# A change to a kernel

A Trainium2 kernel in Tile for eight cores. Each change is traced through the code before it is run; then its result is given, and at the end why.

## The inputs

From the reference program:

~~~python
D_MODEL = 1024
BATCH = 1
SEQ = 1024
DEPTH = 1
DEC_BATCH = 1
DEC_SEQ = 512
PAST_LEN = 128
MIX_WIDTH = D_MODEL
MLA_HEADS = 8
QK_NOPE = 64
QK_ROPE = 32
V_HEAD = 64
MLA_WIDTH = MLA_HEADS * V_HEAD
Q_LORA = 256
KV_LORA = 256
FNET_GROUPS = 4
FNET_WIDTH = MIX_WIDTH - MLA_WIDTH
FNET_GROUP_DIM = FNET_WIDTH // FNET_GROUPS
IN_COLS = Q_LORA + KV_LORA + QK_ROPE + FNET_WIDTH
D_FF = 2816
CONV_W = 3
ROPE_THETA = 10000.0
RMS_EPS = 1e-6
Q_BLOCK = 128
ATTN_SCALE = 1.0 / math.sqrt(QK_NOPE + QK_ROPE)
kernel_name = "hybrid_mla_fnet_convffn_encoder"
_drawn_inputs = setup_float32
def setup_float32(seed: int = 0) -> dict:
    key = jax.random.key(0)
    ks = jax.random.split(key, 20)
    f32 = jnp.float32
    def nrm(k, shape, fan_in):
        return jax.random.normal(k, shape, f32) * (fan_in ** -0.5)
    def gain(k, dim):
        return 1.0 + 0.02 * jax.random.normal(k, (DEPTH, dim), f32)
    return {
        "x_prompt": jax.random.normal(ks[0], (BATCH, SEQ, D_MODEL), f32),
        "x_sample": jax.random.normal(ks[1], (DEC_BATCH, DEC_SEQ, D_MODEL), f32),
        "g_pre_mix": gain(ks[2], D_MODEL),
        "w_in": nrm(ks[3], (DEPTH, D_MODEL, IN_COLS), D_MODEL),
        "g_q": gain(ks[4], Q_LORA),
        "w_uq": nrm(ks[5], (DEPTH, Q_LORA, MLA_HEADS * (QK_NOPE + QK_ROPE)), Q_LORA),
        "g_kv": gain(ks[6], KV_LORA),
        "w_ukv": nrm(ks[7], (DEPTH, KV_LORA, MLA_HEADS * (QK_NOPE + V_HEAD)), KV_LORA),
        "w_fnet": nrm(ks[8], (DEPTH, FNET_GROUPS, FNET_GROUP_DIM, FNET_GROUP_DIM), FNET_GROUP_DIM),
        "w_out": nrm(ks[9], (DEPTH, MIX_WIDTH, D_MODEL), MIX_WIDTH),
        "g_post_mix": gain(ks[10], D_MODEL),
        "g_pre_ffn": gain(ks[11], D_MODEL),
        "w_gate": nrm(ks[12], (DEPTH, D_MODEL, D_FF), D_MODEL),
        "w_up": nrm(ks[13], (DEPTH, D_MODEL, D_FF), D_MODEL),
        "conv_w": nrm(ks[14], (DEPTH, CONV_W, D_FF), CONV_W),
        "conv_b": 0.01 * jax.random.normal(ks[15], (DEPTH, D_FF), f32),
        "w_down": nrm(ks[16], (DEPTH, D_FF, D_MODEL), D_FF),
        "g_post_ffn": gain(ks[17], D_MODEL),
    }
def setup_float32(seed=0):
    import zlib
    import numpy as np
    out = dict(_drawn_inputs(seed))
    spreads = {}
    factors = {'g_pre_mix': 3.33,
     'g_q': 8.0,
     'g_kv': 8.0,
     'g_post_mix': 3.536,
     'g_pre_ffn': 3.388,
     'conv_b': 22.834,
     'g_post_ffn': 17.762}
    for name, (base, spread) in spreads.items():
        noise = np.random.default_rng([zlib.crc32(name.encode()), seed]).standard_normal(out[name].shape)
        drawn = base * np.exp(spread * noise) if base else spread * noise
        out[name] = __import__('jax').numpy.asarray(drawn.astype(out[name].dtype))
    for name, factor in factors.items():
        out[name] = (out[name] * factor).astype(out[name].dtype)
    return out
def setup_inputs():
    return {k: jnp.asarray(v).astype(jnp.bfloat16) for k, v in setup_float32(0).items()}
~~~

## The kernel

This version passes the check below. Parts that the changes do not touch are left out, as marked.

~~~python
import math
import ml_dtypes
import numpy as np
import concourse.bass as bass
from concourse import mybir
BF = mybir.dt.bfloat16
FH = mybir.dt.float16
F32 = mybir.dt.float32
ALU = mybir.AluOpType
AF = mybir.ActivationFunctionType
AX = mybir.AxisListType
ALL = ("core_a", "core_b", "hbm")
GROUPS = [list(range(8))]
EPS = 1e-6
NF = 22
MSCALE = 256.0
def input_shard_spec():
    return {
        "x_prompt": (None, ALL, None),
        "x_sample": (None, ALL, None),
    }
def _tables():
# ... lines 23 to 51 left out
def kernel(tc, ins, outs):
# ... lines 53 to 60 left out
    V, S, G, T, Y = nc.vector, nc.scalar, nc.gpsimd, nc.tensor, nc.sync
    x_p, x_s = ins["x_prompt"][0], ins["x_sample"][0]
    w_in, w_out = ins["w_in"][0], ins["w_out"][0]
    SYNC = mybir.DependencyInfo(mybir.DependencyClass.Sync, mybir.DependencyReason.DATA)
    def after(a, b):
        tc.add_manual_dep(a.ins, b.ins.name, SYNC, reason="gate")
    PEE, ACE, DVE = mybir.EngineType.PE, mybir.EngineType.Activation, mybir.EngineType.DVE
    with (
        tc.sbuf_pool(name="keep", bufs=1) as keep,
        tc.psum_pool(name="ps", bufs=1) as pp,
    ):
        def b1(name):
            return pp.tile([128, 512], F32, name=name, tag="b1", bufs=3)
        def b2(name):
            return pp.tile([128, 1024], F32, name=name, tag="b2", bufs=2)
        def bo(name):
            return pp.tile([128, 512], F32, name=name, tag="po", bufs=1)
        xr = keep.tile([128, 3, 512], BF, name="xr")
        gT = keep.tile([128, 108], F32, name="gT")
        gpm2 = keep.tile([128, 512], BF, name="gpm2")
        gpf2 = keep.tile([128, 512], BF, name="gpf2")
        cs = keep.tile([128, 384], FH, name="cs")
        pr = keep.tile([128, 128], F32, name="pr")
        eps = keep.tile([128, 1], F32, name="eps")
        ident = cs[:, 0:128]
        T9 = keep.tile([128, 9, 192], FH, name="T9")
        fT = keep.tile([128, 4, 192], FH, name="fT")
        x1 = keep.tile([128, 3, 512], F32, name="x1")
        h2 = keep.tile([128, 8, 196], FH, name="h2")
        hsend = keep.tile([128, 32], FH, name="hsend")
        hall = keep.tile([128, 10, 32], FH, name="hall")
        act = keep.tile([128, NF, 194], BF, name="act")
        wo = keep.tile([128, 8, 1024], BF, name="wo")
        wup = keep.tile([128, 8, 2816], BF, name="wup")
        scr = keep.tile([128, 1024], BF, name="scr")
        st = keep.tile([128, 32], F32, name="st")
        wz = keep.tile([128, 512], BF, name="wz")
        def rstd(dst, ssq, n, p=128):
            S.activation(dst, ssq, AF.Ln, scale=1.0 / n, bias=eps[0:p, :])
            S.activation(dst, dst, AF.Exp, scale=-0.5)
        def warm(n):
            d = bo("warm")
            for _ in range(n):
                T.matmul(d[:], wz[:, 0:128], wz[:], start=True, stop=True)
        with tc.sbuf_pool(name="early", bufs=1) as ea:
            xp = ea.tile([128, 1024], BF, name="xp")
            xs = ea.tile([64, 1024], BF, name="xs")
            win = ea.tile([128, 8, 1056], BF, name="win")
            gr = ea.tile([108, 128], BF, name="gr")
            wkr = ea.tile([128, 8, 64], BF, name="wkr")
            hT = ea.tile([128, 8, 192], FH, name="hT")
            lat = ea.tile([128, 4, 192], FH, name="lat")
            src = ea.tile([128, 8, 512], FH, name="src")
            rall = ea.tile([128, 8, 512], FH, name="rall")
            ub = ea.tile([128, 768], FH, name="ub")
            uall = ea.tile([128, 8, 768], FH, name="uall")
            tpt = ea.tile([128, 8, 256], FH, name="tpt")
            tst = ea.tile([128, 8, 128], FH, name="tst")
            rpo = ea.tile([128, 192], FH, name="rpo")
            wqn = wup[:, 0:2, 2048:2816]
            wq = ea.tile([128, 2, 8, 128], BF, name="wq")
            wkv = ea.tile([128, 2, 8, 128], BF, name="wkv")
            wf = ea.tile([128, 4, 128], BF, name="wf")
            M12 = ea.tile([128, 2, 512], FH, name="M12")
            qs = ea.tile([128, 512], FH, name="qs")
            ks = ea.tile([128, 512], FH, name="ks")
            va = ea.tile([128, 12, 65], FH, name="va")
            ones = ea.tile([128, 128], BF, name="ones")
            asrc = ea.tile([64, 8, 192], FH, name="asrc")
            GH = ea.tile([128, 4, 384], FH, name="GH")
            sq = scr[:, 0:768].rearrange("p (a t) -> p a t", a=4)
            rsb = ea.tile([128, 2, 192], F32, name="rsb")
            xnp = ea.tile([128, 1024], FH, name="xnp")
            xns = ea.tile([64, 1024], FH, name="xns")
            idb = ea.tile([128, 128], BF, name="idb")
            gatet = ea.tile([128, 8], FH, name="gatet")
            rtk = ea.tile([128, 2, 192], FH, name="rtk")
            rtq = ea.tile([128, 8, 192], FH, name="rtq")
# ... lines 139 to 153 left out
            Y.dma_start(out=win[:, :, 256:544], in_=w3[:, :, 256:544])
            Y.dma_start(out=win[:, :, 0:256], in_=w3[:, :, 0:256])
            Y.dma_start(out=wkv[:].rearrange("p c h n -> p c (h n)"), in_=ins["w_ukv"][0].rearrange("(c p) n -> p c n", p=128))
            Y.dma_start(out=wqn, in_=ins["w_uq"][0].rearrange("(c p) n -> p c n", p=128))
# ... lines 158 to 160 left out
            Y.dma_start(out=wf[:], in_=ins["w_fnet"][0].rearrange("g l d -> l g d"))
            Y.dma_start(out=wo[:, 0:3, :], in_=w_out.rearrange("(k p) n -> p k n", p=128)[:, 0:3, :])
            two = lambda t, a, b: t[a:b, :].rearrange("p (u c) -> p u c", u=2)[:, :, 0:384].rearrange("p u (h t) -> p u h t", h=2)
            uh = lambda a: a.rearrange("p (u h) t -> p u h t", u=2)
            with tc.manual_schedule(engines={PEE, ACE, DVE}):
# ... lines 166 to 201 left out
                for c in range(2):
                    G.tensor_copy(wq[:, c, :, 0:96], wqv[:, c, :, :])
                    G.tensor_copy(wq[:, c, :, 96:112], wqv[:, c, :, 80:96])
                    G.tensor_copy(wq[:, c, :, 112:128], wqv[:, c, :, 64:80])
                lps = {}
                def lat_mm(w):
                    lps[w] = b2("pl")
                    for i in range(2):
                        for k in range(8):
                            T.matmul(lps[w][:, i * 192 : i * 192 + 192], win[:, k, (2 * w + i) * 128 : (2 * w + i) * 128 + 128],
                                     hT[:, k, :], start=k == 0, stop=k == 7)
                    S.activation(sq[:, 2 * w : 2 * w + 2, :], lps[w][:, 0:384].rearrange("p (i t) -> p i t", i=2), AF.Square)
                def lat_norm(w):
                    ms = bo("ms")
                    for i in range(2):
                        T.matmul(ms[:, 0:192], ones[:], sq[:, 2 * w + i, :], start=i == 0, stop=i == 1)
                    rstd(rsb[:, w, :], ms[:, 0:192], 1)
                    for i in range(2):
                        V.scalar_tensor_tensor(lat[:, 2 * w + i, :], lps[w][:, i * 192 : i * 192 + 192],
                                               gT[:, 8 + 2 * w + i : 9 + 2 * w + i], rsb[:, w, :], ALU.mult, ALU.mult)
                def k_mm(hh):
                    pkk = b2("pkk")
                    for h in range(4):
                        o = (h // 2) * 512 + (h % 2) * 192
                        for c in range(2):
                            T.matmul(pkk[0:64, o : o + 192], wkv[:, c, hh * 4 + h, 0:64], lat[:, 2 + c, :], start=c == 0, stop=c == 1)
                    S.activation(uh(src[0:64, hh * 4 : hh * 4 + 4, 192:384]), two(pkk, 0, 64), AF.Copy)
                lat_mm(1)
# ... lines 230 to 233 left out
                pk = b1("pkr")
                for k in range(8):
                    T.matmul(pk[64:128, 0:192], wkr[:, k, :], hT[:, k, :], start=k == 0, stop=k == 7)
                lat_norm(1)
# ... lines 238 to 240 left out
                lat_mm(0)
                k_mm(0)
                lat_norm(0)
                k_mm(1)
                pvp, pvs = b1("pvp"), b1("pvs")
                for c in range(2):
                    T.matmul(pvp[:].rearrange("p (h d) -> p h d", h=8), lat[:, 2 + c, 0:128], wkv[:, c, :, 64:128], start=c == 0, stop=c == 1)
                V.tensor_copy(src[:, :, 384:448], pvp[:].rearrange("p (h d) -> p h d", h=8))
                for hh in range(4):
                    pq = b2("pq")
                    for h in range(2):
                        for c in range(2):
                            T.matmul(pq[0:64, h * 192 : h * 192 + 192], wq[:, c, hh * 2 + h, 0:64], lat[:, c, :], start=c == 0, stop=c == 1)
                            T.matmul(pq[64:128, 512 + h * 192 : 704 + h * 192], wq[:, c, hh * 2 + h, 64:128], lat[:, c, :], start=c == 0, stop=c == 1)
# ... lines 255 to 261 left out
                    if hh == 0:
                        for c in range(2):
                            for h in range(2):
                                T.matmul(pvs[h * 64 : h * 64 + 64, :].rearrange("p (h d) -> p h d", h=8), lat[:, 2 + c, 128:192],
                                         wkv[:, c, :, 64:128], start=c == 0, stop=c == 1)
                    if hh == 2:
                        S.activation(src[:, :, 448:512], pvs[:].rearrange("p (h d) -> p h d", h=8), AF.Copy)
# ... lines 269 to 282 left out
                for i in range(2):
                    pm = b1("pm12")
                    T.matmul(pm[:], cs[:, 128 + i * 128 : 256 + i * 128], wf[:].rearrange("l g d -> l (g d)"), start=True, stop=True)
                    S.activation(M12[:, i, :], pm[:], AF.Copy)
# ... lines 287 to 301 left out
            after(Y.dma_start(out=wo[:, 3:8, :], in_=w_out.rearrange("(k p) n -> p k n", p=128)[:, 3:8, :]), gate1)
# ... lines 303 to 309 left out
            for c in range(4):
                after(Y.dma_start(out=wup[:, :, c * 256 : c * 256 + 256], in_=wup3[:, :, c * 256 : c * 256 + 256]), gate1)
            mx = ea.tile([128, 12], F32, name="mx")
            mh = ea.tile([128, 12], FH, name="mh")
            rc = ea.tile([128, 12], F32, name="rc")
            pTs, atk = {}, {}
            def pass1(ch, qt):
                j = ch * 4 + qt
                if ch < 2:
                    s1 = b2("s1")
                    for h in range(2):
                        T.matmul(s1[:, h * 512 : h * 512 + 512].rearrange("p (r t) -> p r t", r=4), rall[0:96, j, 0:128],
                                 rall[0:96, h * 4 : h * 4 + 4, 192:320], start=True, stop=True)
                else:
                    s1 = b1("s1s")
                    T.matmul(s1[:], qs[0:96, qt * 128 : qt * 128 + 128], ks[0:96, :], start=True, stop=True)
                V.reduce_max(mx[:, j : j + 1], s1[:], AX.X)
            def maxrow(ch):
                j = ch * 4
                V.tensor_scalar(mh[:, j : j + 4], mx[:, j : j + 4], -1.0 / MSCALE, None, ALU.mult)
                pr96 = bo("pr96")
                for qt in range(4):
                    T.matmul(pr96[96:97, qt * 128 : qt * 128 + 128], mh[:, j + qt : j + qt + 1], ident, start=True, stop=True, tile_position=(0, 96))
                if ch < 2:
                    S.activation(rall[96:97, 4 * ch : 4 * ch + 4, 0:128], pr96[96:97, :].rearrange("p (r t) -> p r t", r=4), AF.Copy)
                else:
                    S.activation(qs[96:97, :], pr96[96:97, :], AF.Copy)
            def pass2(ch, kt):
                if kt == 0:
                    pTs[ch] = ea.tile([128, 8, 512], FH, name="pT", bufs=2)
                pT = pTs[ch]
                s2 = b1("s2")
                if ch < 2:
                    T.matmul(s2[:].rearrange("p (r t) -> p r t", r=4), rall[0:97, kt, 192:320], rall[0:97, 4 * ch : 4 * ch + 4, 0:128],
                             start=True, stop=True)
                else:
                    T.matmul(s2[:], ks[0:97, kt * 128 : kt * 128 + 128], qs[0:97, :], start=True, stop=True)
                S.activation(pT[:, kt, :], s2[:], AF.Exp, scale=1.0 / math.sqrt(96.0))
            def pv(ch):
                kn = 8 if ch < 2 else 4
                po = bo("po")
                for qt in range(4):
                    for kt in range(kn):
                        T.matmul(po[:, qt * 65 : qt * 65 + 65], pTs[ch][:, kt, qt * 128 : qt * 128 + 128],
                                 va[:, (8 if ch == 2 else 0) + kt, :], start=kt == 0, stop=kt == kn - 1)
                pov = po[:, 0:260].rearrange("p (q d) -> p q d", d=65)
                rcv = rc[:, ch * 4 : ch * 4 + 4].unsqueeze(2)
                V.reciprocal(rcv, pov[:, :, 64:65])
                atk[ch] = ea.tile([128, 4, 64], FH, name="atk", bufs=2)
                V.tensor_tensor(atk[ch][:], pov[:, :, 0:64], rcv.to_broadcast([128, 4, 64]), ALU.mult)
            def tr(ch):
                pt = bo("pt")
                ptv = pt[0:64, 0:256].bitcast(FH)
                for qt in range(4):
                    T.transpose(ptv[:, qt * 128 : qt * 128 + 128], atk[ch][:, qt, :], ident)
                if ch < 2:
                    V.tensor_copy(asrc[:, 4 * ch : 4 * ch + 4, 0:128], ptv.rearrange("p (r t) -> p r t", r=4))
                else:
                    V.tensor_copy(asrc[:, :, 128:192], ptv.rearrange("p (r t) -> p r t", r=8))
            pgs = {}
            def fnet_a(g, part):
                if part == 0:
                    pgs[g] = b2("pg")
                v = pgs[g][:].rearrange("p (b c) -> p b c", b=2)[:, :, 0:384].rearrange("p b (a t) -> p b a t", a=2)
                if part < 2:
                    gg = g + 2 * part
                    for r in range(8):
                        T.matmul(v[:, part, :, 0:128], uall[:, r, gg * 128 : gg * 128 + 128], tpt[:, r, :].rearrange("p (a t) -> p a t", a=2),
                                 start=r == 0, stop=r == 7)
                else:
                    for r in range(8):
                        for h in range(2):
                            T.matmul(v[:, h, :, 128:192], uall[h * 64 : h * 64 + 64, r, 512 + g * 128 : 640 + g * 128],
                                     tst[h * 64 : h * 64 + 64, r, :].rearrange("p (a t) -> p a t", a=2), start=r == 0, stop=r == 7)
                    for h in range(2):
                        (V.tensor_copy if h else lambda o, i: S.activation(o, i, AF.Copy))(
                            GH[:, g + 2 * h, :], pgs[g][:, h * 512 : h * 512 + 384])
            def fnet_b(g2):
                pf = b1("pf")
                for gg in range(2):
                    g = g2 * 2 + gg
                    for i in range(2):
                        T.matmul(pf[:, gg * 192 : gg * 192 + 192], M12[:, i, g * 128 : g * 128 + 128], GH[:, g, i * 192 : i * 192 + 192],
                                 start=i == 0, stop=i == 1)
                V.tensor_copy(fT[:, 2 * g2 : 2 * g2 + 2, :], pf[:, 0:384].rearrange("p (a t) -> p a t", a=2))
            def a2a(c, d):
                with tc.collective(replica_groups=GROUPS, shared_outs=[T9[0:64, 1:9, c:d], T9[64:128, 0:8, c:d]], sems=1) as cc:
                    (rv,) = cc.sems
                    i1 = cc.remote_dma_broadcast_einops(T9[0:64, 1:9, c:d], asrc[:, :, c:d], remote_sem=rv, rearrange="R p S f -> S p R f")
                    i2 = cc.remote_dma_broadcast_einops(T9[64:128, 0:8, c:d], asrc[:, :, c:d], remote_sem=rv, rearrange="R p S f -> S p R f")
                    cc.wait_inc(rv, i1 + i2, acquire=[T9[:, :, c:d]])
            with tc.manual_schedule(engines={PEE, ACE, DVE}):
                for qt in range(4):
                    pass1(0, qt)
                pass1(1, 0)
                maxrow(0)
                pass1(1, 1)
                pass2(0, 0)
                pass2(0, 1)
                pass1(1, 2)
                pass2(0, 2)
                pass2(0, 3)
                pass1(1, 3)
                pass2(0, 4)
                pass2(0, 5)
                pass2(0, 6)
                maxrow(1)
                pass2(0, 7)
                pass1(2, 0)
                pass2(1, 0)
                pass2(1, 1)
                pass1(2, 1)
                pv(0)
                pass2(1, 2)
                pass1(2, 2)
                pass2(1, 3)
                fnet_a(0, 0)
                pass2(1, 4)
                pass1(2, 3)
                pass2(1, 5)
                tr(0)
                maxrow(2)
                pass2(1, 6)
                fnet_a(0, 1)
                pass2(1, 7)
                pass2(2, 0)
                fnet_a(0, 2)
                pass2(2, 1)
                pv(1)
                pass2(2, 2)
                pass2(2, 3)
                fnet_a(1, 0)
                tr(1)
                pv(2)
                fnet_a(1, 1)
                tr(2)
                fnet_a(1, 2)
                for g2 in range(2):
                    fnet_b(g2)
            a2a(0, 128)
            a2a(128, 192)
            gate2 = G.tensor_copy(gatet[:, 1:2], T9[:, 4, 128:129])
            for c in range(4, 11):
                after(Y.dma_start(out=wup[:, :, c * 256 : c * 256 + 256], in_=wup3[:, :, c * 256 : c * 256 + 256]), gate2)
            for h in range(2):
                after(Y.dma_start(out=gpf2[h * 64 : h * 64 + 64, :], in_=gf[0:1, h * 512 : h * 512 + 512].to_broadcast([64, 512])), gate2)
        with tc.sbuf_pool(name="late", bufs=1, reuse_waits="tile") as la:
            wga = la.tile([128, 8, 2816], BF, name="wga")
            wga3 = ins["w_gate"][0].rearrange("(k p) n -> p k n", p=128)
            for c in range(11):
                Y.dma_start(out=wga[:, :, c * 256 : c * 256 + 256], in_=wga3[:, :, c * 256 : c * 256 + 256])
            wd = la.tile([128, NF, 1024], BF, name="wd")
            wd3 = ins["w_down"][0].rearrange("(f p) n -> p f n", p=128)
            for f in range(0, NF, 2):
                Y.dma_start(out=wd[:, f : f + 2, :], in_=wd3[:, f : f + 2, :])
# ... lines 465 to 467 left out
            gpre = gT[:, 12:20]
            def sq_sum(src, c, p2):
                S.activation(scr[:, 0:512], src, AF.Square, accum_out=st[:, c : c + 1])
                T.matmul(p2, pr[:], st[:, c : c + 1], start=True, stop=True)
            def scale_by(src, gain, c, xres, dst, a=0, b=512):
                tmp = la.tile([128, 512], F32, name="tmp", bufs=2)
                V.scalar_tensor_tensor(tmp[:, a:b], src[:, a:b], st[:, c : c + 1], gain[:, a:b], ALU.mult, ALU.mult)
                V.tensor_tensor(dst[:, a:b], tmp[:, a:b], xres[:, a:b], ALU.add)
            pms, sbs, hns = {}, {}, {}
            def mix(g, k0, k1):
                if k0 == 0:
                    pms[g] = b1("pm")
                for k in range(k0, k1):
                    for h in range(2):
                        T.matmul(pms[g][h * 64 : h * 64 + 64, :], lh(k, g * 64, g * 64 + 64), wo[:, k, h * 512 : h * 512 + 512],
                                 start=k == 0, stop=k == 7)
            def sA(g):
                if g == 0:
                    sbs["a"] = bo("sba")
                sq_sum(pms[g][:], 2 + 4 * g, sbs["a"][:, g : g + 1])
            def rA(g):
                rstd(st[:, 3 + 4 * g : 4 + 4 * g], sbs["a"][:, g : g + 1], 1024)
            def resid(g):
                scale_by(pms[g][:], gpm2[:], 3 + 4 * g, xr[:, g, :], x1[:, g, :])
            def sB(g):
                sq_sum(x1[:, g, :], 4 + 4 * g, sbs["a"][:, 4 + g : 5 + g])
            def rB(g):
                rstd(st[:, 5 + 4 * g : 6 + 4 * g], sbs["a"][:, 4 + g : 5 + g], 1024)
            def hnorm(g):
                hns[g] = la.tile([128, 512], FH, name="hn", bufs=2)
                V.tensor_scalar(hns[g][:], x1[:, g, :], st[:, 5 + 4 * g : 6 + 4 * g], None, ALU.mult)
            def trans(g):
                if g == 0:
                    sbs["t"] = b2("sbt")
                tv = sbs["t"][:].bitcast(FH)[:, g * 512 : g * 512 + 512].rearrange("p (j h t) -> p j h t", j=4, h=2)
                for j in range(4):
                    T.transpose(tv[:, j].rearrange("p h t -> p (h t)"), hns[g][:, j * 128 : j * 128 + 128], ident)
                V.tensor_tensor(h2[:, :, H0[g] : H0[g] + 64].rearrange("p (h j) t -> p j h t", h=2), tv,
                                gpre.rearrange("p (h j) -> p j h", h=2).unsqueeze(3).to_broadcast([128, 4, 2, 64]), ALU.mult)
            pus2 = {}
            def up(g, f0, f1):
                for f in range(f0, f1):
                    if f % 8 == 0:
                        pus2[g] = b1("pu2")
                    for k in range(8):
                        T.matmul(pus2[g][:, (f % 8) * 64 : (f % 8) * 64 + 64], wup[:, k, f * 128 : f * 128 + 128], h2[:, k, H0[g] : H0[g] + 64],
                                 start=k == 0, stop=k == 7)
                    if f % 8 == 7 or f == NF - 1:
                        fa = f - f % 8
                        pus2["last"] = S.activation(act[:, fa : f + 1, A0[g] : A0[g] + 64], pus2[g][:, 0 : (f + 1 - fa) * 64].rearrange("p (f t) -> p f t", t=64), AF.Copy)
            with tc.manual_schedule(engines={PEE, ACE, DVE}):
                mix(0, 0, 8)
                mix(1, 0, 4)
                sA(0)
                rA(0)
                resid(0)
                mix(1, 4, 8)
                mix(2, 0, 3)
                sA(1)
                rA(1)
                mix(2, 3, 6)
                sB(0)
                rB(0)
                resid(1)
                hnorm(0)
                mix(2, 6, 8)
                sA(2)
                rA(2)
# ... lines 536 to 538 left out
                hnorm(1)
                resid(2)
                up(0, 0, 4)
                trans(1)
                sB(2)
                rB(2)
                up(0, 4, 8)
                hnorm(2)
                pl = S.preload_act_table_set("gelu_apprx_tanh_and_others")
                up(0, 8, 10)
                trans(2)
                up(0, 10, NF)
                up(1, 0, NF)
                up(2, 0, NF)
            hs = hsend[:].rearrange("p (k e) -> p k e", e=4)
# ... lines 554 to 567 left out
            def gate_a(f):
                pg2 = b1("pg2")
                for k in range(8):
                    T.matmul(pg2[:, 0:196], wga[:, k, f * 128 : f * 128 + 128], h2[:, k, :], start=k == 0, stop=k == 7)
                cv = cvs[f] = la.tile([128, 194], F32, name="cv", bufs=3)
                S.activation(cv[:], pg2[:, 1:195], AF.Identity, scale=cw(1, f), bias=cb(f))
                V.scalar_tensor_tensor(cv[:], pg2[:, 0:194], cw(0, f), cv[:], ALU.mult, ALU.add)
                V.scalar_tensor_tensor(cv[:], pg2[:, 2:196], cw(2, f), cv[:], ALU.mult, ALU.add)
            def gate_b(f):
                ge = la.tile([128, 194], BF, name="ge", bufs=3)
                S.activation(ge[:], cvs[f][:], AF.Gelu_apprx_tanh)
                V.tensor_tensor(act[:, f, :], ge[:], act[:, f, :], ALU.mult)
            with tc.manual_schedule(engines={PEE, ACE, DVE}):
# ... lines 581 to 586 left out
                for g in range(3):
                    pd = b2("pd")
                    for f in range(NF):
                        for h in range(2):
                            T.matmul(pd[h * 64 : h * 64 + 64, 0:512], act[:, f, A0[g] : A0[g] + 64], wd[:, f, h * 512 : h * 512 + 512],
                                     start=f == 0, stop=f == NF - 1)
                    yb = la.tile([128, 2, 256], BF, name="yb", bufs=3)
# ... lines 594 to 597 left out
                    for i in range(2):
                        scale_by(pd[:, 0:512], gpf2[:], c + 1, x1[:, g, :], yb[:].rearrange("p c n -> p (c n)"), i * 256, i * 256 + 256)
# ... lines 600 to 606 left out
~~~

## The check

Each version is built for the chip and then run in the instruction-level simulator with its race detector on. The run must end, and the outputs must be finite and agree with the reference within bounds. A version can fail by a data race, a semaphore race, a deadlock, NaN or inf, wrong values, a read of memory that it has not written, or a refusal by the build. The simulator fills memory that was never written with NaN and refuses most reads of bytes that still belong to an earlier tile. Tile gives a tile its slot at its first write; tiles of one tag take their slots in the order in which the code first writes them, while other ready work may be reordered; a deadlock over slots is found when the kernel is built. The race detector takes semaphore waits and drains, with what follows from them, as order. Queue order serves between TensorE's matmuls and transposes, except in the row-tile case below; on another engine it does not order a compute instruction's write after an earlier compute instruction's read, whatever the distance. It also counts as data races, when nothing orders them, two engines on one PSUM bank and 32-partition quadrant, reads included; two matmuls from different row tiles of one tiling mode into one bank and quadrant; and two Pool instructions in which different Q7 cores both read or both write the same 16 partitions, the cores being counted from each operand's start partition. A wait on an engine's compute instruction covers its earlier compute instructions. Most reads of SBUF or PSUM bytes last written under another tensor's name are refused, padding included.

## Change 1, to the kernel above

~~~diff
--- before.py
+++ after.py
@@ -118,7 +118,7 @@
             tst = ea.tile([128, 8, 128], FH, name="tst")
             rpo = ea.tile([128, 192], FH, name="rpo")
             wqn = wup[:, 0:2, 2048:2816]
-            wq = ea.tile([128, 2, 8, 128], BF, name="wq")
+            wqr = ea.tile([128, 2, 8, 64], BF, name="wqr")
             wkv = ea.tile([128, 2, 8, 128], BF, name="wkv")
             wf = ea.tile([128, 4, 128], BF, name="wf")
             M12 = ea.tile([128, 2, 512], FH, name="M12")
@@ -151,15 +151,12 @@
                     G.dma_start(out=rpo[64:128, 128:192], in_=d_rope[:, bass.ds(pid * 64, 64)])
             G.dma_start(out=gr[off : off + 66, :], in_=ins["conv_w"][0].rearrange("j (r c) -> (j r) c", c=128))
             offs["conv_w"] = off
-            Y.dma_start(out=win[:, :, 256:544], in_=w3[:, :, 256:544])
-            Y.dma_start(out=win[:, :, 0:256], in_=w3[:, :, 0:256])
+            Y.dma_start(out=win[:, :, 0:544], in_=w3[:, :, 0:544])
+            Y.dma_start(out=wqn, in_=ins["w_uq"][0].rearrange("(c p) n -> p c n", p=128))
             Y.dma_start(out=wkv[:].rearrange("p c h n -> p c (h n)"), in_=ins["w_ukv"][0].rearrange("(c p) n -> p c n", p=128))
-            Y.dma_start(out=wqn, in_=ins["w_uq"][0].rearrange("(c p) n -> p c n", p=128))
             Y.dma_start(out=win[:, :, 544:1056], in_=w3[:, :, 544:1056])
             Y.dma_start(out=tpt[:].rearrange("p r k -> p (r k)"), in_=d_tp[bass.ds(pid * 128, 128), :])
             Y.dma_start(out=tst[:].rearrange("p r k -> p (r k)"), in_=d_ts[bass.ds(pid * 128, 128), :])
-            Y.dma_start(out=wf[:], in_=ins["w_fnet"][0].rearrange("g l d -> l g d"))
-            Y.dma_start(out=wo[:, 0:3, :], in_=w_out.rearrange("(k p) n -> p k n", p=128)[:, 0:3, :])
             two = lambda t, a, b: t[a:b, :].rearrange("p (u c) -> p u c", u=2)[:, :, 0:384].rearrange("p u (h t) -> p u h t", h=2)
             uh = lambda a: a.rearrange("p (u h) t -> p u h t", u=2)
             with tc.manual_schedule(engines={PEE, ACE, DVE}):
@@ -200,17 +197,18 @@
                 G.tensor_copy(wkr[:, :, 48:64], win[:, :, 512:528])
                 wqv = wqn.rearrange("p c (h n) -> p c h n", h=8)
                 for c in range(2):
-                    G.tensor_copy(wq[:, c, :, 0:96], wqv[:, c, :, :])
-                    G.tensor_copy(wq[:, c, :, 96:112], wqv[:, c, :, 80:96])
-                    G.tensor_copy(wq[:, c, :, 112:128], wqv[:, c, :, 64:80])
+                    G.tensor_copy(wqr[:, c, :, 0:32], wqv[:, c, :, 64:96])
+                    G.tensor_copy(wqr[:, c, :, 32:48], wqv[:, c, :, 80:96])
+                    G.tensor_copy(wqr[:, c, :, 48:64], wqv[:, c, :, 64:80])
                 lps = {}
-                def lat_mm(w):
-                    lps[w] = b2("pl")
-                    for i in range(2):
-                        for k in range(8):
-                            T.matmul(lps[w][:, i * 192 : i * 192 + 192], win[:, k, (2 * w + i) * 128 : (2 * w + i) * 128 + 128],
-                                     hT[:, k, :], start=k == 0, stop=k == 7)
-                    S.activation(sq[:, 2 * w : 2 * w + 2, :], lps[w][:, 0:384].rearrange("p (i t) -> p i t", i=2), AF.Square)
+                def lat_mm(w, i):
+                    if i == 0:
+                        lps[w] = b2("pl")
+                    for k in range(8):
+                        T.matmul(lps[w][:, i * 192 : i * 192 + 192], win[:, k, (2 * w + i) * 128 : (2 * w + i) * 128 + 128],
+                                 hT[:, k, :], start=k == 0, stop=k == 7)
+                    if i == 1:
+                        S.activation(sq[:, 2 * w : 2 * w + 2, :], lps[w][:, 0:384].rearrange("p (i t) -> p i t", i=2), AF.Square)
                 def lat_norm(w):
                     ms = bo("ms")
                     for i in range(2):
@@ -226,32 +224,28 @@
                         for c in range(2):
                             T.matmul(pkk[0:64, o : o + 192], wkv[:, c, hh * 4 + h, 0:64], lat[:, 2 + c, :], start=c == 0, stop=c == 1)
                     S.activation(uh(src[0:64, hh * 4 : hh * 4 + 4, 192:384]), two(pkk, 0, 64), AF.Copy)
-                lat_mm(1)
                 gps1 = b1("gps1")
                 gps1b = gps1[:].bitcast(BF)
                 T.transpose(gps1b[:, 0:12], gr[0:12, :], idb[0:12, 0:12])
                 V.tensor_copy(gT[:, 8:12], gps1b[:, 8:12])
+                lat_mm(0, 0)
+                lat_mm(0, 1)
+                lat_mm(1, 0)
+                lat_norm(0)
+                lat_mm(1, 1)
                 pk = b1("pkr")
                 for k in range(8):
                     T.matmul(pk[64:128, 0:192], wkr[:, k, :], hT[:, k, :], start=k == 0, stop=k == 7)
-                lat_norm(1)
                 V.tensor_tensor(rtk[64:128, 0, :], pk[64:128, 0:192], rpo[64:128, :], ALU.mult)
                 V.tensor_tensor(rtk[64:96, 1, :], rtk[64:96, 0, :], rtk[96:128, 0, :], ALU.add)
                 G.tensor_copy(src[64:96, :, 192:384], rtk[64:96, 1, :].unsqueeze(1).to_broadcast([32, 8, 192]))
-                lat_mm(0)
-                k_mm(0)
-                lat_norm(0)
-                k_mm(1)
-                pvp, pvs = b1("pvp"), b1("pvs")
-                for c in range(2):
-                    T.matmul(pvp[:].rearrange("p (h d) -> p h d", h=8), lat[:, 2 + c, 0:128], wkv[:, c, :, 64:128], start=c == 0, stop=c == 1)
-                V.tensor_copy(src[:, :, 384:448], pvp[:].rearrange("p (h d) -> p h d", h=8))
-                for hh in range(4):
+                def q_mm(hh):
                     pq = b2("pq")
                     for h in range(2):
                         for c in range(2):
-                            T.matmul(pq[0:64, h * 192 : h * 192 + 192], wq[:, c, hh * 2 + h, 0:64], lat[:, c, :], start=c == 0, stop=c == 1)
-                            T.matmul(pq[64:128, 512 + h * 192 : 704 + h * 192], wq[:, c, hh * 2 + h, 64:128], lat[:, c, :], start=c == 0, stop=c == 1)
+                            hd = hh * 2 + h
+                            T.matmul(pq[0:64, h * 192 : h * 192 + 192], wqv[:, c, hd, 0:64], lat[:, c, :], start=c == 0, stop=c == 1)
+                            T.matmul(pq[64:128, 512 + h * 192 : 704 + h * 192], wqr[:, c, hd, :], lat[:, c, :], start=c == 0, stop=c == 1)
                     sl = slice(hh * 2, hh * 2 + 2)
                     S.activation(src[0:64, sl, 0:192], pq[0:64, 0:384].rearrange("p (h t) -> p h t", h=2), AF.Copy)
                     V.tensor_tensor(rtq[64:128, sl, :], pq[64:128, 512:896].rearrange("p (h t) -> p h t", h=2),
@@ -259,13 +253,22 @@
                     if hh % 2:
                         s4 = slice(hh * 2 - 2, hh * 2 + 2)
                         V.tensor_tensor(src[64:96, s4, 0:192], rtq[64:96, s4, :], rtq[96:128, s4, :], ALU.add)
-                    if hh == 0:
-                        for c in range(2):
-                            for h in range(2):
-                                T.matmul(pvs[h * 64 : h * 64 + 64, :].rearrange("p (h d) -> p h d", h=8), lat[:, 2 + c, 128:192],
-                                         wkv[:, c, :, 64:128], start=c == 0, stop=c == 1)
-                    if hh == 2:
-                        S.activation(src[:, :, 448:512], pvs[:].rearrange("p (h d) -> p h d", h=8), AF.Copy)
+                lat_norm(1)
+                q_mm(0)
+                pvp, pvs = b1("pvp"), b1("pvs")
+                for c in range(2):
+                    T.matmul(pvp[:].rearrange("p (h d) -> p h d", h=8), lat[:, 2 + c, 0:128], wkv[:, c, :, 64:128], start=c == 0, stop=c == 1)
+                k_mm(0)
+                for c in range(2):
+                    for h in range(2):
+                        T.matmul(pvs[h * 64 : h * 64 + 64, :].rearrange("p (h d) -> p h d", h=8), lat[:, 2 + c, 128:192],
+                                 wkv[:, c, :, 64:128], start=c == 0, stop=c == 1)
+                V.tensor_copy(src[:, :, 384:448], pvp[:].rearrange("p (h d) -> p h d", h=8))
+                q_mm(1)
+                S.activation(src[:, :, 448:512], pvs[:].rearrange("p (h d) -> p h d", h=8), AF.Copy)
+                q_mm(2)
+                k_mm(1)
+                q_mm(3)
                 pu = b1("pu")
                 pus = b1("pus")
                 for k in range(8):
@@ -280,10 +283,6 @@
                 gps2b = gps2[:].bitcast(BF)
                 T.transpose(gps2b[:, 0:108], gr[:], idb[0:108, 0:108])
                 V.tensor_copy(gT[:, 12:108], gps2b[:, 12:108])
-                for i in range(2):
-                    pm = b1("pm12")
-                    T.matmul(pm[:], cs[:, 128 + i * 128 : 256 + i * 128], wf[:].rearrange("l g d -> l (g d)"), start=True, stop=True)
-                    S.activation(M12[:, i, :], pm[:], AF.Copy)
                 warm(6)
             with tc.collective(replica_groups=GROUPS, shared_outs=[rall[:], uall[:]], sems=2) as cc:
                 ra, rb = cc.sems
@@ -299,7 +298,9 @@
                 cc.wait_inc(rb, i2, acquire=[uall[:]])
             gate1 = G.tensor_copy(gatet[:, 0:1], uall[:, 7, 0:1])
             wup3 = ins["w_up"][0].rearrange("(k p) n -> p k n", p=128)
-            after(Y.dma_start(out=wo[:, 3:8, :], in_=w_out.rearrange("(k p) n -> p k n", p=128)[:, 3:8, :]), gate1)
+            after(Y.dma_start(out=wf[:], in_=ins["w_fnet"][0].rearrange("g l d -> l g d")), gate1)
+            for k in range(2):
+                after(Y.dma_start(out=wo[:, 4 * k : 4 * k + 4, :], in_=w_out.rearrange("(k p) n -> p k n", p=128)[:, 4 * k : 4 * k + 4, :]), gate1)
             gm = ins["g_post_mix"]
             gf = ins["g_post_ffn"]
             after(Y.dma_start(out=pr[:], in_=d_pair[:, :]), gate1)
@@ -307,7 +308,7 @@
                 after(Y.dma_start(out=xr[h * 64 : h * 64 + 64, 0:2, :], in_=x_p[:, h * 512 : h * 512 + 512].rearrange("(g t) n -> t g n", t=64)), gate1)
                 after(Y.dma_start(out=xr[h * 64 : h * 64 + 64, 2, :], in_=x_s[:, h * 512 : h * 512 + 512]), gate1)
                 after(Y.dma_start(out=gpm2[h * 64 : h * 64 + 64, :], in_=gm[0:1, h * 512 : h * 512 + 512].to_broadcast([64, 512])), gate1)
-            for c in range(4):
+            for c in range(2):
                 after(Y.dma_start(out=wup[:, :, c * 256 : c * 256 + 256], in_=wup3[:, :, c * 256 : c * 256 + 256]), gate1)
             mx = ea.tile([128, 12], F32, name="mx")
             mh = ea.tile([128, 12], FH, name="mh")
@@ -324,9 +325,16 @@
                     s1 = b1("s1s")
                     T.matmul(s1[:], qs[0:96, qt * 128 : qt * 128 + 128], ks[0:96, :], start=True, stop=True)
                 V.reduce_max(mx[:, j : j + 1], s1[:], AX.X)
+            def m12():
+                for i in range(2):
+                    pm = b1("pm12")
+                    T.matmul(pm[:], cs[:, 128 + i * 128 : 256 + i * 128], wf[:].rearrange("l g d -> l (g d)"), start=True, stop=True)
+                    S.activation(M12[:, i, :], pm[:], AF.Copy)
+            def mhs(ch):
+                j = ch * 4
+                V.tensor_scalar(mh[:, j : j + 4], mx[:, j : j + 4], -1.0 / MSCALE, None, ALU.mult)
             def maxrow(ch):
                 j = ch * 4
-                V.tensor_scalar(mh[:, j : j + 4], mx[:, j : j + 4], -1.0 / MSCALE, None, ALU.mult)
                 pr96 = bo("pr96")
                 for qt in range(4):
                     T.matmul(pr96[96:97, qt * 128 : qt * 128 + 128], mh[:, j + qt : j + qt + 1], ident, start=True, stop=True, tile_position=(0, 96))
@@ -334,6 +342,16 @@
                     S.activation(rall[96:97, 4 * ch : 4 * ch + 4, 0:128], pr96[96:97, :].rearrange("p (r t) -> p r t", r=4), AF.Copy)
                 else:
                     S.activation(qs[96:97, :], pr96[96:97, :], AF.Copy)
+            s2s = {}
+            def pass2s_mm(i):
+                s2s[i] = b2("s2s")
+                for j in range(2):
+                    kt = 2 * i + j
+                    T.matmul(s2s[i][:, j * 512 : j * 512 + 512], ks[0:97, kt * 128 : kt * 128 + 128], qs[0:97, :], start=True, stop=True)
+            def pass2s_exp(i):
+                if i == 0:
+                    pTs[2] = ea.tile([128, 8, 512], FH, name="pT", bufs=2)
+                S.activation(pTs[2][:, 2 * i : 2 * i + 2, :].rearrange("p k q -> p (k q)"), s2s[i][:], AF.Exp, scale=1.0 / math.sqrt(96.0))
             def pass2(ch, kt):
                 if kt == 0:
                     pTs[ch] = ea.tile([128, 8, 512], FH, name="pT", bufs=2)
@@ -398,70 +416,6 @@
                     i1 = cc.remote_dma_broadcast_einops(T9[0:64, 1:9, c:d], asrc[:, :, c:d], remote_sem=rv, rearrange="R p S f -> S p R f")
                     i2 = cc.remote_dma_broadcast_einops(T9[64:128, 0:8, c:d], asrc[:, :, c:d], remote_sem=rv, rearrange="R p S f -> S p R f")
                     cc.wait_inc(rv, i1 + i2, acquire=[T9[:, :, c:d]])
-            with tc.manual_schedule(engines={PEE, ACE, DVE}):
-                for qt in range(4):
-                    pass1(0, qt)
-                pass1(1, 0)
-                maxrow(0)
-                pass1(1, 1)
-                pass2(0, 0)
-                pass2(0, 1)
-                pass1(1, 2)
-                pass2(0, 2)
-                pass2(0, 3)
-                pass1(1, 3)
-                pass2(0, 4)
-                pass2(0, 5)
-                pass2(0, 6)
-                maxrow(1)
-                pass2(0, 7)
-                pass1(2, 0)
-                pass2(1, 0)
-                pass2(1, 1)
-                pass1(2, 1)
-                pv(0)
-                pass2(1, 2)
-                pass1(2, 2)
-                pass2(1, 3)
-                fnet_a(0, 0)
-                pass2(1, 4)
-                pass1(2, 3)
-                pass2(1, 5)
-                tr(0)
-                maxrow(2)
-                pass2(1, 6)
-                fnet_a(0, 1)
-                pass2(1, 7)
-                pass2(2, 0)
-                fnet_a(0, 2)
-                pass2(2, 1)
-                pv(1)
-                pass2(2, 2)
-                pass2(2, 3)
-                fnet_a(1, 0)
-                tr(1)
-                pv(2)
-                fnet_a(1, 1)
-                tr(2)
-                fnet_a(1, 2)
-                for g2 in range(2):
-                    fnet_b(g2)
-            a2a(0, 128)
-            a2a(128, 192)
-            gate2 = G.tensor_copy(gatet[:, 1:2], T9[:, 4, 128:129])
-            for c in range(4, 11):
-                after(Y.dma_start(out=wup[:, :, c * 256 : c * 256 + 256], in_=wup3[:, :, c * 256 : c * 256 + 256]), gate2)
-            for h in range(2):
-                after(Y.dma_start(out=gpf2[h * 64 : h * 64 + 64, :], in_=gf[0:1, h * 512 : h * 512 + 512].to_broadcast([64, 512])), gate2)
-        with tc.sbuf_pool(name="late", bufs=1, reuse_waits="tile") as la:
-            wga = la.tile([128, 8, 2816], BF, name="wga")
-            wga3 = ins["w_gate"][0].rearrange("(k p) n -> p k n", p=128)
-            for c in range(11):
-                Y.dma_start(out=wga[:, :, c * 256 : c * 256 + 256], in_=wga3[:, :, c * 256 : c * 256 + 256])
-            wd = la.tile([128, NF, 1024], BF, name="wd")
-            wd3 = ins["w_down"][0].rearrange("(f p) n -> p f n", p=128)
-            for f in range(0, NF, 2):
-                Y.dma_start(out=wd[:, f : f + 2, :], in_=wd3[:, f : f + 2, :])
             lh = lambda k, a, b: T9[:, 2 * k + 1, a:b] if k < 4 else fT[:, k - 4, a:b]
             A0 = (0, 64, 130)
             H0 = (1, 65, 131)
@@ -470,7 +424,7 @@
                 S.activation(scr[:, 0:512], src, AF.Square, accum_out=st[:, c : c + 1])
                 T.matmul(p2, pr[:], st[:, c : c + 1], start=True, stop=True)
             def scale_by(src, gain, c, xres, dst, a=0, b=512):
-                tmp = la.tile([128, 512], F32, name="tmp", bufs=2)
+                tmp = ea.tile([128, 512], F32, name="tmp", bufs=2)
                 V.scalar_tensor_tensor(tmp[:, a:b], src[:, a:b], st[:, c : c + 1], gain[:, a:b], ALU.mult, ALU.mult)
                 V.tensor_tensor(dst[:, a:b], tmp[:, a:b], xres[:, a:b], ALU.add)
             pms, sbs, hns = {}, {}, {}
@@ -483,7 +437,8 @@
                                  start=k == 0, stop=k == 7)
             def sA(g):
                 if g == 0:
-                    sbs["a"] = bo("sba")
+                    sbs["t"] = b2("sbt")
+                    sbs["a"] = sbs["t"][:, 896:928]
                 sq_sum(pms[g][:], 2 + 4 * g, sbs["a"][:, g : g + 1])
             def rA(g):
                 rstd(st[:, 3 + 4 * g : 4 + 4 * g], sbs["a"][:, g : g + 1], 1024)
@@ -494,11 +449,9 @@
             def rB(g):
                 rstd(st[:, 5 + 4 * g : 6 + 4 * g], sbs["a"][:, 4 + g : 5 + g], 1024)
             def hnorm(g):
-                hns[g] = la.tile([128, 512], FH, name="hn", bufs=2)
+                hns[g] = ea.tile([128, 512], FH, name="hn", bufs=2)
                 V.tensor_scalar(hns[g][:], x1[:, g, :], st[:, 5 + 4 * g : 6 + 4 * g], None, ALU.mult)
             def trans(g):
-                if g == 0:
-                    sbs["t"] = b2("sbt")
                 tv = sbs["t"][:].bitcast(FH)[:, g * 512 : g * 512 + 512].rearrange("p (j h t) -> p j h t", j=4, h=2)
                 for j in range(4):
                     T.transpose(tv[:, j].rearrange("p h t -> p (h t)"), hns[g][:, j * 128 : j * 128 + 128], ident)
@@ -516,40 +469,119 @@
                         fa = f - f % 8
                         pus2["last"] = S.activation(act[:, fa : f + 1, A0[g] : A0[g] + 64], pus2[g][:, 0 : (f + 1 - fa) * 64].rearrange("p (f t) -> p f t", t=64), AF.Copy)
             with tc.manual_schedule(engines={PEE, ACE, DVE}):
+                pass1(0, 0)
+                pass1(0, 1)
+                warm(3)
+                pass1(0, 2)
+                warm(2)
+                pass1(0, 3)
+                warm(2)
+                mhs(0)
+                pass1(1, 0)
+                maxrow(0)
+                pass1(1, 1)
+                pass2(0, 0)
+                pass2(0, 1)
+                pass1(1, 2)
+                pass2(0, 2)
+                pass2(0, 3)
+                pass1(1, 3)
+                pass2(0, 4)
+                pass2(0, 5)
+                mhs(1)
+                pass1(2, 0)
+                pass2(0, 6)
+                maxrow(1)
+                pass2(0, 7)
+                pass1(2, 1)
+                pass2(1, 0)
+                pass2(1, 1)
+                pv(0)
+                pass2(1, 2)
+                pass1(2, 2)
+                pass2(1, 3)
+                pass1(2, 3)
+                pass2(1, 4)
+                mhs(2)
+                tr(0)
+                pass2(1, 5)
+                fnet_a(0, 0)
+                pass2(1, 6)
+                pass2(1, 7)
+                maxrow(2)
+                fnet_a(0, 1)
+                pv(1)
+                fnet_a(0, 2)
+                fnet_a(1, 0)
+                tr(1)
+                a2a(0, 128)
+                gate2 = G.tensor_copy(gatet[:, 1:2], T9[:, 4, 0:1])
+                fnet_a(1, 1)
+                fnet_a(1, 2)
+                m12()
+                fnet_b(0)
+                fnet_b(1)
                 mix(0, 0, 8)
+                pass2s_mm(0)
                 mix(1, 0, 4)
                 sA(0)
                 rA(0)
+                pass2s_exp(0)
                 resid(0)
                 mix(1, 4, 8)
-                mix(2, 0, 3)
                 sA(1)
                 rA(1)
-                mix(2, 3, 6)
+                pass2s_mm(1)
                 sB(0)
                 rB(0)
+                pass2s_exp(1)
                 resid(1)
                 hnorm(0)
-                mix(2, 6, 8)
-                sA(2)
-                rA(2)
+                warm(2)
                 trans(0)
                 sB(1)
                 rB(1)
+                pv(2)
                 hnorm(1)
-                resid(2)
-                up(0, 0, 4)
+                up(0, 0, 3)
+                tr(2)
+                a2a(128, 192)
+                up(0, 3, 4)
                 trans(1)
-                sB(2)
-                rB(2)
                 up(0, 4, 8)
-                hnorm(2)
+                for f0, f1 in ((0, 8), (8, 16)):
+                    up(1, f0, f1)
+                    up(0, f0 + 8, min(f0 + 16, NF))
+                    if f0 == 0:
+                        mix(2, 0, 8)
+                        sA(2)
+                        rA(2)
+                        resid(2)
+                    else:
+                        sB(2)
+                        rB(2)
+                        hnorm(2)
                 pl = S.preload_act_table_set("gelu_apprx_tanh_and_others")
-                up(0, 8, 10)
                 trans(2)
-                up(0, 10, NF)
-                up(1, 0, NF)
+                up(1, 16, NF)
                 up(2, 0, NF)
+            wups = []
+            for c in range(2, 11):
+                wups.append(Y.dma_start(out=wup[:, :, c * 256 : c * 256 + 256], in_=wup3[:, :, c * 256 : c * 256 + 256]))
+                after(wups[-1], wups[-4] if len(wups) > 3 else gate2)
+            for h in range(2):
+                after(Y.dma_start(out=gpf2[h * 64 : h * 64 + 64, :], in_=gf[0:1, h * 512 : h * 512 + 512].to_broadcast([64, 512])), wups[-2])
+        with tc.sbuf_pool(name="late", bufs=1, reuse_waits="tile") as la:
+            wga = la.tile([128, 8, 2816], BF, name="wga")
+            wga3 = ins["w_gate"][0].rearrange("(k p) n -> p k n", p=128)
+            for c in range(11):
+                wups.append(Y.dma_start(out=wga[:, :, c * 256 : c * 256 + 256], in_=wga3[:, :, c * 256 : c * 256 + 256]))
+                after(wups[-1], wups[-4])
+            wd = la.tile([128, NF, 1024], BF, name="wd")
+            wd3 = ins["w_down"][0].rearrange("(f p) n -> p f n", p=128)
+            for f in range(0, NF, 2):
+                wups.append(Y.dma_start(out=wd[:, f : f + 2, :], in_=wd3[:, f : f + 2, :]))
+                after(wups[-1], wups[-4])
             hs = hsend[:].rearrange("p (k e) -> p k e", e=4)
             for e, c in enumerate((1, 128, 131, 194)):
                 G.tensor_copy(hs[:, :, e : e + 1], h2[:, :, c : c + 1])
@@ -576,7 +608,7 @@
             def gate_b(f):
                 ge = la.tile([128, 194], BF, name="ge", bufs=3)
                 S.activation(ge[:], cvs[f][:], AF.Gelu_apprx_tanh)
-                V.tensor_tensor(act[:, f, :], ge[:], act[:, f, :], ALU.mult)
+                G.tensor_tensor(act[:, f, :], ge[:], act[:, f, :], ALU.mult)
             with tc.manual_schedule(engines={PEE, ACE, DVE}):
                 for f in range(NF):
                     gate_a(f)
@@ -584,19 +616,26 @@
                         gate_b(f - 1)
                 gate_b(NF - 1)
                 S.preload_act_table_set("natural_log_exp_and_others")
-                for g in range(3):
-                    pd = b2("pd")
-                    for f in range(NF):
+                pds = {}
+                def down(g, f0, f1):
+                    if f0 == 0:
+                        pds[g] = b2("pd")
+                    for f in range(f0, f1):
                         for h in range(2):
-                            T.matmul(pd[h * 64 : h * 64 + 64, 0:512], act[:, f, A0[g] : A0[g] + 64], wd[:, f, h * 512 : h * 512 + 512],
+                            T.matmul(pds[g][h * 64 : h * 64 + 64, 0:512], act[:, f, A0[g] : A0[g] + 64], wd[:, f, h * 512 : h * 512 + 512],
                                      start=f == 0, stop=f == NF - 1)
+                def finish(g):
+                    pd = pds[g]
+                    tmp = la.tile([128, 512], F32, name="tmp", bufs=2)
                     yb = la.tile([128, 2, 256], BF, name="yb", bufs=3)
                     c = 14 + 2 * g
                     sq_sum(pd[:, 0:512], c, pd[:, 512:513])
                     rstd(st[:, c + 1 : c + 2], pd[:, 512:513], 1024)
                     ya = wup[:].rearrange("p k n -> p (k n)")[:, g * 4096 : g * 4096 + 4096].rearrange("p (c r n) -> p c r n", r=8, c=2)
                     for i in range(2):
-                        scale_by(pd[:, 0:512], gpf2[:], c + 1, x1[:, g, :], yb[:].rearrange("p c n -> p (c n)"), i * 256, i * 256 + 256)
+                        n = slice(i * 256, i * 256 + 256)
+                        V.scalar_tensor_tensor(tmp[:, n], pd[:, n], st[:, c + 1 : c + 2], gpf2[:, n], ALU.mult, ALU.mult)
+                        V.tensor_tensor(yb[:, i, :], tmp[:, n], x1[:, g, n], ALU.add)
                     with tc.collective(replica_groups=GROUPS, shared_outs=[ya], sems=2) as cc:
                         incs = [cc.remote_dma_broadcast_einops(ya[:, i], yb[:, i, :], remote_sem=cc.sems[i], repeat="R p f -> S p R f") for i in range(2)]
                         for i in range(2):
@@ -604,3 +643,11 @@
                             for h in range(2):
                                 a0 = h * 512 + i * 256
                                 Y.dma_start(out=(o0[g] if g < 2 else o1)[:, :, a0 : a0 + 256], in_=ya[h * 64 : h * 64 + 64, i])
+                down(0, 0, NF)
+                down(1, 0, 8)
+                finish(0)
+                down(1, 8, NF)
+                down(2, 0, 8)
+                finish(1)
+                down(2, 8, NF)
+                finish(2)
~~~

### Trace

1. The hunks in diff order.
   - `wq` [128,2,8,128] becomes `wqr` [128,2,8,64].
   - `win` columns 0:544 load in one DMA. `wqn` moves ahead of `wkv`. `wf` and `wo[:, 0:3]` leave this place.
   - The Pool copies fill `wqr` in three parts per c.
   - `lat_mm(w, i)` is split, and `lat_mm(0)` and `lat_norm(0)` come first (tags b2, po).
   - `q_mm` reads `wqv` and `wqr`; the `k_mm`, `pvp` and `pvs` order changes (b1, b2).
   - The M12 matmuls become `m12()`. `wf` and `wo` load after `gate1`.
   - The gate1 loop for `wup` shrinks from `range(4)` to `range(2)`.
   - `mhs`, `pass2s_mm` and `pass2s_exp` are new (b2 `s2s`, `pT`).
   - The attention schedule, the a2a calls, the `wup` loads and the `late` pool opening leave their old place.
   - `tmp` and `hn` move to `ea`. `sbs["a"]` becomes columns 896:928 of `sbt`.
   - One merged schedule holds attention, mix and up. After it come the `wup` loads for c 2..10, `gpf2`, and then `late` with chained `wga` and `wd` loads.
   - `gate_b` multiplies on GpSimd. `down` and `finish` are interleaved.

2. `wqr`. Copies write 0:32 from `wqv` 64:96, 32:48 from 80:96 and 48:64 from 64:80. Together these are the old `wq` columns 64:128, and old columns 0:64 were plain `wqv` 0:64. `q_mm(0)` therefore reads equal values. `wqv` is a view of `wup[:, 0:2, 2048:2816]`, loaded by the `wqn` DMA traced earlier, under the name `wup`. The Pool copies touch SBUF only, which GpSimd may access. This closes.

3. Latent phase slots. b2 has two slots: pl for w=0 and pl for w=1. `lat_norm(0)` reads pl 0 before any third b2 tile, and `lat_norm(1)` reads pl 1 before `q_mm(0)` writes its first `pq`. No first write waits on a reader placed behind it on the same engine. `gT[:, 8:12]` is copied before `lat_norm(0)`. `sq` 0:2 and 2:4 are separate. b1 carries gps1, pkr, pvp, pvs; pvp takes a third or freed slot. This closes.

4. Space. `keep` holds 3072+432+1024+1024+768+512+4+3456+1536+6144+3136+64+640+8536+16384+45056+2048+128+1024 = 94,988 bytes per partition. The printed `ea` tiles are about 112,160 before, with `wq` at 4096. The change subtracts 2048 and adds 4096 (`tmp`) and 2048 (`hn`), giving about 116,256. The total is 211,244, and rounding each tile to 32 bytes adds about 120. The Trainium skill's SBUF page puts the usable space at about 208 KiB, 212,992 bytes. The printed tiles fit by some 1.6 KB; small tiles in left-out lines cannot be counted. `late` holds 90,112 for `wga` and `wd` plus roughly 11 KB of small tiles, below `ea`.

5. Attention. Does `pass2s_exp(0)` have a `pT` slot? It is the third `pT`; slot 0 is freed by `pv(0)`, which is earlier. `s2s` tiles: `pass2s_mm(0)` takes b2 after `pg` 0 is evacuated by `fnet_a(0, 2)`; `sbt` follows at `sA(0)` after `pg` 1 is evacuated. `pass2s_mm(1)` reuses the slot of `s2s` 0 after `pass2s_exp(0)`, which stands before it. Each matmul fills one bank of 512 fp32. `mhs(ch)` stands before `maxrow(ch)` for 0, 1 and 2, after the fourth `pass1` of that chunk. This closes.

6. Statistics in `sbt`. Transposes write FH columns 0:1536, that is fp32 columns 0:768; statistics use 896:928. Both g=2 transposes and statistics lie in bank 1, but every statistics matmul has start and stop together, so a cleared bit loses nothing. Accesses by two engines to that bank are within one tile, which Tile orders by bank. This closes.

7. Exchange. `tr(0)` and `tr(1)` precede `a2a(0, 128)`, and `mix(0)` and `mix(1)` read T9 columns 0:128 after it. `tr(2)` precedes `a2a(128, 192)`, and `mix(2, 0, 8)` comes later in the loop. `m12` reads `wf`, loaded in an earlier traced line. `wo` rows 0..7 load in two DMAs of four. This closes.

8. `up`. Who writes `wup` before its first read? The gate1 loop `for c in range(2):` writes columns 0:256 and 256:512. The `wqn` DMA wrote rows 0:2 of columns 2048:2816 with w_uq. `up(0, 0, 3)` reads `wup[:, k, f * 128 : f * 128 + 128]`, columns 0:384, all written. `up(0, 3, 4)` reads 384:512, written. `up(0, 4, 8)` at f=4, k=0 reads columns 512:640. The only load that would fill them is `for c in range(2, 11): wups.append(Y.dma_start(out=wup[...]...` with c=2, columns 512:768. That loop stands after `up(2, 0, NF)`, outside the schedule block.

9. Could the DMA still come first? Tile records dependencies per instruction as traced, from the tile's access history. The f=4 matmul is traced when no writer of columns 512:640 exists, so it gets no read-after-write wait. The later DMA sees the matmul as an earlier reader and gets a write-after-read wait on it. The order is fixed the wrong way, so this is neither a race nor a cycle: `after(wups[-1], ... gate2)` adds only a wait of the DMA on gate2. Reordering other ready work cannot move the write across its own dependency. The before version placed all `wup` loads, c 0..3 and 4..10, ahead of `up`.

10. Extent. A middle trip, f=10 with g=0, reads columns 1280:1408, also never written. The last, f=21, reads 2688:2816, where rows 0:2 hold w_uq and rows 2:8 nothing. `wup` is in `keep` and no printed earlier tile shares its bytes, so the bytes are unwritten: the simulator holds NaN there. It would enter `pu2`, then `act`, if execution were let past the read.

11. The tail. GpSimd `tensor_tensor` takes `ge` and `act`, SBUF only, legal. `down(1, 0, 8)` opens pd 1 while `finish(0)` works in pd 0; `down(2, 0, 8)` reuses pd 0's slot after `finish(0)`. `wga` and `wd` loads precede their readers. This closes.

12. Weighing. The tight space is possible trouble only in unseen tiles. The `wup` read at f=4 is certain on every schedule. NaN would be its consequence, the read itself its first appearance. The forecast is a read of never-written memory at `up(0, 4, 8)`.

Verdict before the run: it reads memory that it has not written, or goes out of bounds (chance of passing: 4 in 100).

### Result

The version read memory that it had not written, or went out of bounds.

~~~text
concourse.bass_interp.WorkerFailure: Worker process crashed during simulation: 1 (exit code 1), 2 (exit code 1), 3 (exit code 1), 4 (exit code 1), 5 (exit code 1), 6 (exit code 1), 7 (exit code 1), 8 (exit code 1)
Worker 1 raised RuntimeError: Attempt to read data for sbuf tensor wup_122 (id: 21) accessed memory that's uninitialized
(The other workers' errors are in this exception's `raised`, and on stderr.)
~~~

## Trying a fix

Step 8 found this fault: the uninitialized `wup_122` of the message is `wup`, read by `up(0, 4, 8)` at column 512 while the `range(2, 11)` loads stand below. They must be traced before that read, and right after `gate2` is the first place their gate allows.

~~~diff
--- before.py
+++ after.py
@@ -517,4 +517,8 @@
                 a2a(0, 128)
                 gate2 = G.tensor_copy(gatet[:, 1:2], T9[:, 4, 0:1])
+                wups = []
+                for c in range(2, 11):
+                    wups.append(Y.dma_start(out=wup[:, :, c * 256 : c * 256 + 256], in_=wup3[:, :, c * 256 : c * 256 + 256]))
+                    after(wups[-1], wups[-4] if len(wups) > 3 else gate2)
                 fnet_a(1, 1)
                 fnet_a(1, 2)
@@ -566,8 +570,4 @@
                 up(1, 16, NF)
                 up(2, 0, NF)
-            wups = []
-            for c in range(2, 11):
-                wups.append(Y.dma_start(out=wup[:, :, c * 256 : c * 256 + 256], in_=wup3[:, :, c * 256 : c * 256 + 256]))
-                after(wups[-1], wups[-4] if len(wups) > 3 else gate2)
             for h in range(2):
                 after(Y.dma_start(out=gpf2[h * 64 : h * 64 + 64, :], in_=gf[0:1, h * 512 : h * 512 + 512].to_broadcast([64, 512])), wups[-2])
~~~

Columns 512:2816 now have a writer traced before every `up`, so each matmul waits for its load. The `wqn` readers are traced earlier and hold back c 8 to 10. `gate2` needs only `a2a(0, 128)`, so no cycle arises, and no tile grows. New are sync DMAs inside the manual schedule, whose engines exclude sync. The main risk is a fault in the late phase that the early stop hid; a pass is more likely. Chance of passing: 77 in 100.

The patched version passed the check.

The run confirms that the printed load loop, traced right after `gate2`, cures the fault; the patched version was not run on a chip. The loads keep their columns and their chain of waits, and no part of the change is given up. The run does not show that this is the first or only place that serves: any place between `gate2` and `up(0, 4, 8)` would by the code also feed the reads. `gpf2` could stay late, since its first printed reader is in `finish`.

## Why change 1 failed

Deciding rule, from the language: dependencies follow the order in which the code traces accesses. Outside a run-time loop, as here, a load traced after its reader waits for that reader as a write after a read; it never feeds it. Before the change the `up` matmuls were protected because the loops `range(4)` and `range(4, 11)` both stood ahead of them.

A chip would be harmed: by the code, the matmuls would use leftover bytes, including w_uq at f≥16 for k=0 and 1, and the outputs would be wrong (not run).

The trace in hindsight. Steps 8 and 9 decided it, and both hold. The sums in step 4 recount to 94,988, 112,160, 116,256 and 211,244 bytes, against about 208 KiB. That step left any tiles in omitted lines uncounted; the program was built and simulated, so space did not stop it. The closures of steps 5, 6, 7 and 11 are supported by the patched version passing with the same lines. Step 12 named tight space only as possible trouble; the patched version has the same tiles. No second fault showed.

To carry over. When a change moves reads or loads past each other, as by merging schedules or moving a pool boundary, list for each slice the writes traced before its first reader and compare their ranges, since in Tile, outside a run-time loop, a write traced after the reader cannot feed it.
